# A change to a kernel

A Trainium2 kernel in Tile. Each change is traced through the code before it is run; then its result is given, and at the end why.

## The inputs

From the reference program:

~~~python
D_MODEL = 1024
BATCH = 1
SEQ = 2048
DEPTH = 2
GRID_W = 64
CTX_LEN = 256
ROPE_THETA = 10000.0
Q_BLOCK = 128
EPS = 1e-6
A_HEADS = 8
A_NOPE = 64
A_ROPE = 32
A_V = 64
A_Q_RANK = 384
A_KV_RANK = 256
A_WIDTH = A_HEADS * A_V
A_SCALE = (A_NOPE + A_ROPE) ** -0.5
B_HEADS = 8
B_KV_HEADS = 2
B_GROUP = B_HEADS // B_KV_HEADS
B_HD = 64
B_WIDTH = B_HEADS * B_HD
B_SCALE = B_HD ** -0.5
EVEN_WIDTH = A_WIDTH + B_WIDTH
EVEN_SPLITS = [A_Q_RANK, A_KV_RANK, A_ROPE, A_WIDTH,
               B_HEADS * B_HD, B_KV_HEADS * B_HD, B_KV_HEADS * B_HD, B_WIDTH]
EVEN_IN = sum(EVEN_SPLITS)
C_CHUNK = 128
C_GROUPS = 8
C_WIDTH = 1024
C_GROUP_W = C_WIDTH // C_GROUPS
ODD_IN = 3 * C_WIDTH
N_EVEN = (DEPTH + 1) // 2
N_ODD = DEPTH // 2
DEEPNORM_ALPHA = (2 * DEPTH) ** 0.25
DEEPNORM_BETA = (8 * DEPTH) ** -0.25
kernel_name = 'hybrid_mla_gqa_gmlp_prefix_dit'
_drawn_inputs = setup_inputs
def setup_inputs(seed: int = 0) -> dict:
    key = jax.random.key(seed)
    ks = iter(jax.random.split(key, 32))
    D = D_MODEL
    def nrm(shape, scale):
        return jax.random.normal(next(ks), shape, jnp.float32) * scale
    def gain(shape):
        return 1.0 + nrm(shape, 0.05)
    return {
        'x': nrm((BATCH, SEQ, D), 1.0),
        'c': nrm((BATCH, D), 1.0),
        'ctx': nrm((BATCH, CTX_LEN, D), 1.0),
        'c_ctx': nrm((D,), 1.0),
        'e_w_mod': nrm((N_EVEN, D, 3 * D), D ** -0.5),
        'e_b_mod': nrm((N_EVEN, 3 * D), 0.02),
        'e_w_in': nrm((N_EVEN, D, EVEN_IN), D ** -0.5),
        'e_a_q_norm': gain((N_EVEN, A_Q_RANK)),
        'e_a_kv_norm': gain((N_EVEN, A_KV_RANK)),
        'e_a_w_uq': nrm((N_EVEN, A_Q_RANK, A_HEADS * (A_NOPE + A_ROPE)), A_Q_RANK ** -0.5),
        'e_a_w_ukv': nrm((N_EVEN, A_KV_RANK, A_HEADS * (A_NOPE + A_V)), A_KV_RANK ** -0.5),
        'e_b_q_norm': gain((N_EVEN, B_HD)),
        'e_b_k_norm': gain((N_EVEN, B_HD)),
        'e_w_out': nrm((N_EVEN, EVEN_WIDTH, D), EVEN_WIDTH ** -0.5 * DEEPNORM_BETA),
        'e_ln_g': gain((N_EVEN, D)),
        'e_ln_b': nrm((N_EVEN, D), 0.02),
        'o_w_mod': nrm((N_ODD, D, 3 * D), D ** -0.5),
        'o_b_mod': nrm((N_ODD, 3 * D), 0.02),
        'o_w_in': nrm((N_ODD, D, ODD_IN), D ** -0.5),
        'o_v_ln_g': gain((N_ODD, C_WIDTH)),
        'o_v_ln_b': nrm((N_ODD, C_WIDTH), 0.02),
        'o_w_s': nrm((N_ODD, C_GROUPS, C_CHUNK, C_CHUNK), C_CHUNK ** -0.5),
        'o_b_s': 1.0 + nrm((N_ODD, C_GROUPS, C_CHUNK), 0.02),
        'o_w_out': nrm((N_ODD, C_WIDTH, D), C_WIDTH ** -0.5 * DEEPNORM_BETA),
        'o_ln_g': gain((N_ODD, D)),
        'o_ln_b': nrm((N_ODD, D), 0.02),
    }
def setup_inputs(seed=0):
    import zlib
    import numpy as np
    out = dict(_drawn_inputs(seed))
    spreads = {}
    factors = {'ctx': 8.0,
     'c_ctx': 4.175,
     'e_b_mod': 8.0,
     'e_a_q_norm': 8.0,
     'e_a_kv_norm': 8.0,
     'e_a_w_uq': 5.875,
     'e_b_q_norm': 8.0,
     'e_b_k_norm': 8.0,
     'e_ln_b': 2.789,
     'o_b_mod': 5.175,
     'o_v_ln_g': 7.101,
     'o_v_ln_b': 8.0,
     'o_b_s': 8.0,
     'o_ln_b': 2.811}
    for name, (base, spread) in spreads.items():
        noise = np.random.default_rng([zlib.crc32(name.encode()), seed]).standard_normal(out[name].shape)
        drawn = base * np.exp(spread * noise) if base else spread * noise
        out[name] = __import__('jax').numpy.asarray(drawn.astype(out[name].dtype))
    for name, factor in factors.items():
        out[name] = (out[name] * factor).astype(out[name].dtype)
    return out
~~~

## The kernel

This version passes the check below. Parts that the changes do not touch are left out, as marked.

~~~python
# ... lines 1 to 3 stand in the diff
import concourse.bacc as bacc
import concourse.bass as bass
import concourse.tile as tile
from concourse import mybir
from concourse.bass_utils import run_bass_kernel_spmd
F32 = mybir.dt.float32
F32R = mybir.dt.float32r
AF = mybir.ActivationFunctionType
ALU = mybir.AluOpType
AX = mybir.AxisListType
PSUM = bass.MemoryType.PSUM
P = 128
D = 1024
NK = D // P
SEQ = 2048
CTX = 256
NT = SEQ + CTX
NTT = NT // P
CH = 512
EPS = 1e-6
NH = 8
QR, KVR = 384, 256
NOPE, ROPE, DV = 64, 32, 64
HD = 64
SA = (NOPE + ROPE) ** -0.5
SB = HD ** -0.5
ALPHA = 4 ** 0.25
SHUF_B = [(j + 16) % 32 for j in range(32)]
SHUF_A = [(j // 16) * 16 + (j + 8) % 16 for j in range(32)]
class Env:
    pass
def consts(e):
    nc, I = e.nc, e.ins
    g = e.glob
    e.ident = g.tile([P, P], F32, name="ident")
    nc.sync.dma_start(e.ident, I["ident"])
    e.ones = g.tile([P, P], F32, name="ones")
    nc.vector.memset(e.ones, 1.0)
# ... lines 42 to 50 stand in the diff
    with tc.tile_pool(name="p1c", bufs=1) as cp, tc.tile_pool(name="p1", bufs=2, reuse_waits="tile") as sp, \
            tc.tile_pool(name="p1ps", bufs=1, space=PSUM, reuse_waits="tile") as pp:
        ap = early.enter_context(tc.tile_pool(name="p1a", bufs=2, side="right", reuse_waits="tile"))
        sc = cp.tile([P, NK, 2], F32, name="sc")
        nc.sync.dma_start(sc, I["cc"])
        nc.scalar.activation(sc, sc, AF.Silu)
        bmod = cp.tile([P, 16], F32, name="bmod")
        nc.sync.dma_start(bmod, I["bmod"])
# ... lines 59 to 68 stand in the diff
            src = I["ctxT"] if c < 0 else I["xT"][:, c * CH:(c + 1) * CH]
            src = src.rearrange("(k p) t -> p k t", p=P)
            r = sp.tile([P, 2, CH], F32, name="xr", tag=tag, bufs=bufs)
            nc.sync.dma_start(r[:, :, :CTX if c < 0 else CH], src[:, 2 * kk:2 * kk + 2, :])
            return r
        ring = [("wr", 2), ("wh", 3), ("wl", 3), ("wh", 3), ("wl", 3), ("wh", 3), ("wl", 3), ("wr", 2)]
        mps = pp.tile([P, 16, 2], F32, name="mps", tag="misc", bufs=2)
        for j in range(4):
            ps = pp.tile([P, CH], F32, name="ps", tag="ps", bufs=4)
            for kk in range(4):
                tag, bufs = ring[(4 * j + kk) % 8]
                w = sp.tile([P, 2, CH], F32, name="wr", tag=tag, bufs=bufs)
                nc.sync.dma_start(w, I["e_w_mod"].rearrange("(k p) f -> p k f", p=P)[:, 2 * kk:2 * kk + 2, j * CH:(j + 1) * CH])
                for k in range(2):
                    nc.tensor.matmul(ps[:2, :], lhsT=sc[:, 2 * kk + k, :], rhs=w[:, k, :],
                                     start=kk + k == 0, stop=kk + k == 4)
            mrow = ap.tile([2, CH], F32, name="mrow", tag="sq", bufs=4)
            nc.scalar.activation(mrow, ps[:2, :], AF.Copy)
            for i in range(4):
                nc.tensor.transpose(mps[:, 4 * j + i, :], mrow[:, i * P:(i + 1) * P], e.ident[:2, :2])
            if j == 2:
                raw = {(c, kk): raws(c, kk, "xl", 9) for c in (-1, 0) for kk in range(4)}
        md = cp.tile([P, 2, 16], F32, name="md")
# ... lines 92 to 98 stand in the diff
                n *= s
            nc.sync.dma_start(w[:, :n], src)
            h = sp.tile([P, 1024], F32R, name="wh", tag="wh", bufs=3)
            l = sp.tile([P, 1024], F32R, name="wl", tag="wl", bufs=3)
            nc.gpsimd.tensor_scalar(out=h[:, :n], in0=w[:, :n], scalar1=1.0, scalar2=0.0, op0=ALU.mult, op1=ALU.add)
            nc.vector.tensor_tensor(out=l[:, :n], in0=w[:, :n], in1=h[:, :n].bitcast(F32), op=ALU.subtract)
            if len(shape) == 3:
                return tuple(t[:, :n].rearrange("p (a b) -> p a b", a=shape[1]) for t in (h, l))
            return tuple(t[:, :n].rearrange("p (a b c) -> p a b c", a=shape[1], b=shape[2]) for t in (h, l))
        def acts(c):
            n = CTX if c < 0 else CH
            pool, bufs = (ap, 4) if c < 0 else (sp, 9)
            tag = "xc" if c < 0 else "x"
            ci = 1 if c < 0 else 0
            H, L = [], []
            for kk in range(4):
                r = raw[c, kk] if (c, kk) in raw else raws(c, kk)
                h = pool.tile([P, 2, n], F32R, name="xh", tag=tag + "h", bufs=bufs)
                l = pool.tile([P, 2, n], F32R, name="xl", tag=tag + "l", bufs=bufs)
                for k in range(2 * kk, 2 * kk + 2):
                    nc.scalar.activation(r[:, k % 2, :n], r[:, k % 2, :n], AF.Identity, scale=md[:, ci, 8 + k:9 + k],
                                         bias=md[:, ci, k:k + 1])
                nc.gpsimd.tensor_scalar(out=h, in0=r[:, :, :n], scalar1=1.0, scalar2=0.0, op0=ALU.mult, op1=ALU.add)
                nc.vector.tensor_tensor(out=l, in0=r[:, :, :n], in1=h.bitcast(F32), op=ALU.subtract)
                H += [h[:, k, :] for k in range(2)]
                L += [l[:, k, :] for k in range(2)]
            return H, L, n
        def mm3(out, wh, wl, xh, xl, ks):
            n = len(ks)
            for i, k in enumerate(ks):
                nc.tensor.matmul(out, lhsT=wh(k), rhs=xh(k), start=i == 0, stop=False)
                nc.tensor.matmul(out, lhsT=wh(k), rhs=xl(k), start=False, stop=False)
                nc.tensor.matmul(out, lhsT=wl(k), rhs=xh(k), start=False, stop=i == n - 1)
        def gemm(w, x, m=P):
            h, l, n = x
# ... lines 134 to 140 stand in the diff
            m, n = y.shape
            o = sp.tile([P, 2, CH], F32R, name="oo", tag="oo", bufs=3)[:m, :, :n]
            split(e, o[:, 0, :], o[:, 1, :], y)
            nc.sync.dma_start(dst.rearrange("s p t -> p s t"), o.bitcast(F32))
        def rope(t, c, tab, mask):
            m, n = t.shape
            C, S = tab[c]
            s = tmp(m, n, "sq", 4)
            nc.vector.stream_shuffle(s, t, mask=mask)
            nc.gpsimd.tensor_tensor(out=t, in0=t, in1=C[:m], op=ALU.mult)
            nc.vector.tensor_tensor(out=s, in0=s, in1=S[:m], op=ALU.mult)
            nc.vector.tensor_tensor(out=t, in0=t, in1=s, op=ALU.add)
        def tables(name, chunks):
            r = {}
            for c in chunks:
                C = ap.tile([P, CH], F32, name="tc", tag="tc", bufs=2)
                S = ap.tile([P, CH], F32, name="ts", tag="ts", bufs=2)
                nc.sync.dma_start(C, I["cos" + name][:, c * CH:(c + 1) * CH])
# ... lines 159 to 187 stand in the diff
                n = ps.shape[1]
# ... lines 189 to 199 stand in the diff
                n = ps.shape[1]
                a = n // P
                t = tmp(P, n, "t", 6)
                nc.scalar.activation(t, ps, AF.Copy)
                pt = pp.tile([P, CH], F32, name="pt", tag="misc", bufs=2)
                for i in range(a):
                    nc.tensor.transpose(pt[:, i * P:(i + 1) * P], t[:, i * P:(i + 1) * P], e.ident)
                vt = ap.tile([P, 4, 2, 2, DV], F32R, name="vt", tag="vt", bufs=3)
                src = pt.rearrange("p (a g d) -> p a g d", a=4, g=2)[:, :a]
                split(e, vt[:, :a, :, 0, :], vt[:, :a, :, 1, :], src)
# ... lines 210 to 215 stand in the diff
                    ps = gemm(w, X[c])
# ... lines 217 to 224 stand in the diff
            ts, sqs, C2 = {}, {}, {}
            for j in range(2):
                w = weights(I["w1"][6 + j], [P, NK, P])
                for c in xs:
                    ps = gemm(w, X[c])
                    n = ps.shape[1]
                    sq, t = tmp(P, n, "sq", 4), tmp(P, n, "t", 6)
                    nc.scalar.activation(sq, ps, AF.Square)
                    nc.scalar.activation(t, ps, AF.Copy, scale=gkv[:, j:j + 1])
                    ts[c, j] = t
                    if j == 0:
# ... lines 236 to 258 stand in the diff
                for j in range(4):
                    ps = pp.tile([P, CH], F32, name="ps", tag="ps", bufs=4)[:, :n]
# ... lines 261 to 266 stand in the diff
                for a in range(n // P):
                    ps = pp.tile([P, CH], F32, name="ps", tag="ps", bufs=4)
                    mm3(ps, lambda k: C2[c, k][0][:, a * P:(a + 1) * P], lambda k: C2[c, k][1][:, a * P:(a + 1) * P],
                        lambda k: wv[0][:, k, :], lambda k: wv[1][:, k, :], range(2))
                    vt = ap.tile([P, NH, 2, DV], F32R, name="va", tag="vt", bufs=3)
# ... lines 272 to 277 stand in the diff
                for c in qs:
                    ps = gemm(w, X[c])
                    sq, t = tmp(P, CH, "sq", 4), tmp(P, CH, "t", 6)
                    nc.scalar.activation(sq, ps, AF.Square)
                    nc.scalar.activation(t, ps, AF.Copy, scale=gq[:, j:j + 1])
                    if j == 0:
                        sqs[c] = sq
                    else:
# ... lines 286 to 305 stand in the diff
                    query_norms()
                for i in range(2):
                    for c in qs:
                        cs = slice(c * CH, (c + 1) * CH)
                        ps = pp.tile([P, CH], F32, name="ps", tag="ps", bufs=4)
                        mm3(ps, lambda k: w[0][:, i, k, :], lambda k: w[1][:, i, k, :],
                            lambda k: C3[c, k][0], lambda k: C3[c, k][1], range(3))
                        if s < 2:
                            j = 2 * s + i
                            put(ps, e.QN[:, j * P:(j + 1) * P, cs])
                        else:
                            t = tmp(P, CH, "t", 6)
# ... lines 318 to 351 stand in the diff
        g += [e.kp.tile([P, 2, CH], F32R, name="q", tag="q", bufs=2) for u in range(2)]
    else:
        g += [e.carry.tile([P, 4, CH], F32R, name="xc", tag="xc", bufs=1)]
    r, i = Ring(), 0
    r.groups = []
    for t in g:
        n = t.shape[1] // 2
        r.groups.append((i, n, t.rearrange("p (k s) t -> p k s t", s=2)))
        r += [(t[:, 2 * k, :], t[:, 2 * k + 1, :]) for k in range(n)]
        i += n
    return r
class Ring(list):
    pass
def z_load(e, b, group, queue=None):
    i, n, t = group
    cs = slice(b * CH, (b + 1) * CH)
    q = queue or e.nc.sync
    t = t.bitcast(F32)
    q.dma_start(t[:, :, 1, :], e.O[i * P:(i + n) * P, cs].rearrange("(k p) t -> p k t", p=P))
    for u in range(2):
        r = e.R1[2 * i:2 * (i + n), cs].rearrange("(k u) t -> u k t", u=2)[u]
        q.dma_start(t[u * DV:(u + 1) * DV, :, 0, :], r.partition_broadcast(DV))
# ... lines 374 to 386 stand in the diff
    K = e.kp.tile([P, 2, NT], F32R, name="k", tag="k", bufs=2)
    V = e.kp.tile([P, NTT, P], F32R, name="v", tag="v", bufs=2)
    if h < NH:
        load(e, K[:NOPE], e.KA[:, h * NOPE:(h + 1) * NOPE, :].rearrange("s p t -> p s t"))
        load(e, K[NOPE:NOPE + ROPE], e.KR.rearrange("s p t -> p s t"))
        load(e, V, e.VA[h])
    else:
        g = (h - NH) // 4
        for u in range(2):
            load(e, K[u * HD:(u + 1) * HD], e.KB[:, g * HD:(g + 1) * HD, :].rearrange("s p t -> p s t"))
        load(e, V, e.VB[g])
    return [K[:, i, :] for i in range(2)], V
def queries(e, h, g):
    cs = slice(g * CH, (g + 1) * CH)
# ... lines 401 to 410 left out
def attention(e):
    nc, tc = e.nc, e.tc
    SC, EC = 768, 768
    LAG, LEAD, EGAP = 3, 6, 2.25
    with tc.tile_pool(name="atc", bufs=1, reuse_waits="tile") as cp, \
            tc.tile_pool(name="at", bufs=2, reuse_waits="tile") as sp, \
            tc.tile_pool(name="atps", bufs=1, space=PSUM, reuse_waits="tile") as pp:
        e.sums = cp.tile([P, SEQ // P, 2 * NH], F32, name="sums")
        e.parts = cp.tile([P, SEQ // P, 2 * NH, 3], F32, name="parts")
        NG = SEQ // CH
        work = [(h, g) for h in range(2 * NH) for g in range(NG)]
        kv, qs, prs, stats, pts = {}, {}, {}, {}, {}
        acc, gates = {}, {}
        kv[0], qs[0] = e.first
        def score(n, c):
# ... lines 426 to 436 left out
            js = slice(j * P, (j + 1) * P)
# ... lines 438 to 450 left out
            if c == 2:
                nc.vector.tensor_reduce(out=stats[n][:, 3:4], in_=stats[n][:, 0:3], axis=AX.X, op=ALU.max, negate=True)
        def expo(n, c):
            i, j = divmod(n, 4)
            h, g = work[i]
            x = prs[n][:, c * EC:(c + 1) * EC]
            nc.scalar.activation(x, x, AF.Exp, bias=stats[n][:, 3:4], accum_out=e.parts[:, 4 * g + j, h, c:c + 1])
        def turn(s):
            i, t = divmod(s, NTT)
            pt = pp.tile([P, CH], F32, name="pt", tag="pt", bufs=3)
            for j in range(4):
                nc.tensor.transpose(pt[:, j * P:(j + 1) * P], prs[4 * i + j][:, t * P:(t + 1) * P], e.ident)
            ph = sp.tile([P, CH], F32R, name="ph", tag="ph", bufs=LAG + 2)
            pl = sp.tile([P, CH], F32R, name="pl", tag="pl", bufs=LAG + 2)
# ... lines 465 to 472 stand in the diff
        def mul(s):
            i, t = divmod(s, NTT)
            h, g = work[i]
            if t == 0:
                gates[i] = sp.tile([P, CH], F32, name="gt", tag="gt", bufs=2)
                nc.sync.dma_start(gates[i][:DV], e.G[h * DV:(h + 1) * DV, g * CH:(g + 1) * CH])
                acc[i] = pp.tile([P, CH], F32, name="o", tag="o", bufs=1)
            for u, p in enumerate(pts.pop(s)):
                nc.tensor.matmul(acc[i], lhsT=kv[h][1][:, t, :], rhs=p, start=t + u == 0, stop=t + u == NTT)
            if t == NTT - 1:
                ob = sp.tile([P, CH], F32, name="ob", tag="ob", bufs=2)
                o = acc.pop(i)
                nc.scalar.activation(ob[:DV], o[DV:], AF.Copy)
                nc.vector.tensor_tensor(out=ob[:DV], in0=o[:DV], in1=ob[:DV], op=ALU.add)
                (nc.vector if i >= len(work) - NG else nc.gpsimd).tensor_tensor(out=ob[:DV], in0=ob[:DV], in1=gates.pop(i)[:DV], op=ALU.mult)
                (nc.scalar if i == len(work) - 1 else nc.sync).dma_start(e.O[h * DV:(h + 1) * DV, g * CH:(g + 1) * CH], ob[:DV])
        def recip(b):
            qs = slice(4 * b, 4 * b + 4)
            nc.vector.tensor_reduce(out=e.sums[:, qs, :], in_=e.parts[:, qs], axis=AX.X, op=ALU.add)
            nc.vector.reciprocal(e.sums[:, qs, :], e.sums[:, qs, :])
            rp = pp.tile([P, CH], F32, name="rp", tag="pt", bufs=3)
# ... lines 494 to 497 left out
            cs = slice(b * CH, (b + 1) * CH)
# ... lines 499 to 518 left out
        for k in range(NK):
            units.append((end - (NG - 1) * NTT + 4 * k + 12, 5, lambda k: z_split(e, e.Z[0][k], sp.tile([P, CH], F32, name="zt", tag="zt", bufs=2), True), k))
        for u in sorted(units, key=lambda u: u[:2]):
            u[2](*u[3:])
def phase3(e):
    nc, tc, I = e.nc, e.tc, e.ins
    NB = SEQ // CH
    with tc.tile_pool(name="p3", bufs=2, reuse_waits="tile") as sp, \
            tc.tile_pool(name="p3c", bufs=1, reuse_waits="tile") as cp, \
            tc.tile_pool(name="p3ps", bufs=1, space=PSUM, reuse_waits="tile") as pp:
        def row(src, name):
            t = cp.tile([P, D], F32, name=name)
            nc.sync.dma_start(t, src.partition_broadcast(P))
            return t
        def column(src, name):
            t = cp.tile([P, NK], F32, name=name)
# ... lines 535 to 542 stand in the diff
                nc.gpsimd.tensor_scalar(out=C[n], in0=C[n], scalar1=ALPHA, scalar2=0.0, op0=ALU.mult, op1=ALU.add)
            mg, mb = column(I["rows"][0], "mg"), column(I["rows"][1], "mb")
            sh, s1 = column(e.M[1], "sh"), column(e.M[2], "s1")
            nc.vector.tensor_scalar(out=s1, in0=s1, scalar1=1.0, scalar2=None, op0=ALU.add)
            nc.vector.tensor_tensor(out=mg, in0=mg, in1=s1, op=ALU.mult)
            nc.vector.tensor_tensor(out=mb, in0=mb, in1=s1, op=ALU.mult)
            nc.vector.tensor_tensor(out=mb, in0=mb, in1=sh, op=ALU.add)
            C["mg"], C["mb"] = mg, mb
        def late_constants():
            C["vg"], C["vb"] = row(I["rows"][2], "vg"), row(I["rows"][3], "vb")
            C["bs"] = cp.tile([P, 8], F32, name="bs")
            nc.sync.dma_start(C["bs"], I["bs"])
            C["wsh"] = cp.tile([P, 8, P], F32R, name="wsh")
            C["wsl"] = cp.tile([P, 8, P], F32R, name="wsl")
            w = sp.tile([P, 8, P], F32, name="w", tag="w", bufs=2)
            nc.sync.dma_start(w, I["wsT"])
# ... lines 559 to 571 stand in the diff
            view = src.rearrange("(k p) f -> p k f", p=P)
            for cc in range(2):
                cs = slice(c0 + cc * CH, c0 + (cc + 1) * CH)
                ps = [pp.tile([P, CH], F32, name="acc", tag="acc", bufs=6) for t in range(4)]
                def mul(t, kk, w):
                    ts = slice(t * P, (t + 1) * P)
                    for k in range(2):
                        h, l = X[2 * kk + k]
                        first, last = kk + k == 0, kk + k == 4
                        nc.tensor.matmul(ps[t], lhsT=h[:, ts], rhs=w[0][:, k, :], start=first, stop=False)
                        nc.tensor.matmul(ps[t], lhsT=h[:, ts], rhs=w[1][:, k, :], start=False, stop=False)
                        nc.tensor.matmul(ps[t], lhsT=l[:, ts], rhs=w[0][:, k, :], start=False, stop=last)
                    if kk == 3:
# ... lines 585 to 599 left out
        def stats(x):
            st = sp.tile([P, 2, 6], F32, name="st", tag="st", bufs=2)
            for i in range(2):
                nc.vector.bn_stats(st[:, i, :], x[:, i * CH:(i + 1) * CH])
            mv = sp.tile([P, 2], F32, name="mv", tag="mv", bufs=2)
            nc.vector.bn_aggr(mv, st)
            nc.scalar.activation(mv[:, 1:2], mv[:, 1:2], AF.Sqrt, bias=e.eps)
            nc.vector.reciprocal(mv[:, 1:2], mv[:, 1:2])
            return mv[:, 0:1], mv[:, 1:2]
        def norm(x, g, b):
            m, r = stats(x)
            nc.vector.scalar_tensor_tensor(out=x, in0=x, scalar=m, in1=g, op0=ALU.subtract, op1=ALU.mult)
# ... lines 612 to 619 stand in the diff
                nc.vector.tensor_tensor(out=y, in0=ps, in1=C["gate_e"][:, cs], op=ALU.mult)
                nc.vector.scalar_tensor_tensor(out=xr[t][:, cs], in0=xr[t][:, cs], scalar=ALPHA, in1=y, op0=ALU.mult, op1=ALU.add)
                if cc == 1:
                    m, r = stats(xr[t])
                    nc.vector.tensor_scalar(out=xr[t], in0=xr[t], scalar1=m, scalar2=r, op0=ALU.subtract, op1=ALU.mult)
            token_major(Z, I["e_w_out"], 0, evac, halfway, b == 0, pre)
            if b == 0:
                constants()
            for k in range(NK):
                pt = pp.tile([P, CH], F32, name="tp", tag="tp", bufs=2)
                for t in range(4):
                    nc.tensor.transpose(pt[:, t * P:(t + 1) * P], xr[t][:, k * P:(k + 1) * P], e.ident)
                y = tmp("y", 3)
                nc.scalar.activation(y, pt, AF.Identity, scale=C["mg"][:, k:k + 1], bias=C["mb"][:, k:k + 1])
                split(e, *X[k], y)
        def odd_in(b, X, Z, T, v):
# ... lines 636 to 659 left out
            for j in range(16):
                w = weights(I["wug"][j], NK)
                ps = pp.tile([P, CH], F32, name="acc", tag="acc", bufs=6)
# ... lines 663 to 684 left out
                if 4 <= j < 8:
                    nc.gpsimd.tensor_tensor(out=T[:, j - 4, :], in0=T[:, j - 4, :], in1=C["eg"], op=ALU.mult)
                    nc.gpsimd.tensor_tensor(out=T[:, j - 4, :], in0=T[:, j - 4, :], in1=C["eb"], op=ALU.add)
            gated(7, st)
            return U
        def odd_split(U, Z):
            for u, z in zip(U, Z):
                split(e, *z, u)
        def odd_out(b, Z, T):
            xr = [T[:, t, :] for t in range(4)]
            def evac(t, cc, ps):
                cs = slice(cc * CH, (cc + 1) * CH)
                y = tmp("y", 3)
                nc.vector.tensor_tensor(out=y, in0=ps, in1=C["gate_o"][:, cs], op=ALU.mult)
                nc.vector.tensor_tensor(out=xr[t][:, cs], in0=xr[t][:, cs], in1=y, op=ALU.add)
                if cc == 1:
# ... lines 701 to 710 stand in the diff
        for b in range(NB):
            U = odd_in(b, X, Z, T, V)
            if b + 1 < NB:
                even_out(b + 1, Z, Z, V, lambda: odd_split(U, X))
            else:
                odd_split(U, X)
            odd_out(b, X, T)
            X, Z, T, V = Z, X, V, T
def scratch(e):
    tc = e.tc
    e.KA = tc.dram_tile([2, NH * NOPE, NT], F32, name="KA")
    e.KR = tc.dram_tile([2, ROPE, NT], F32, name="KR")
    e.KB = tc.dram_tile([2, P, NT], F32, name="KB")
# ... lines 724 to 728 left out
    e.G = tc.dram_tile([D, SEQ], F32, name="G")
    e.O = tc.dram_tile([D, SEQ], F32, name="O")
    e.R1 = tc.dram_tile([2 * NH, SEQ], F32, name="R1")
    e.M = tc.dram_tile([4, D], F32, name="M")
def program(nc, ins, out, upto=9):
    e = Env()
    e.nc, e.ins, e.out = nc, ins, out
    with tile.TileContext(nc) as tc:
        e.tc = tc
        scratch(e)
        with tc.tile_pool(name="glob", bufs=1) as g, ExitStack() as stay:
# ... lines 740 to 746 left out
            with tc.tile_pool(name="carry", bufs=1, reuse_waits="tile") as e.carry:
# ... lines 748 to 753 left out
def rope_tables(d_rot, reps):
    f4 = np.float32
    half = d_rot // 2
# ... lines 757 to 759 left out
    C = np.zeros((d_rot, SEQ), f4)
    S = np.zeros((d_rot, SEQ), f4)
# ... lines 762 to 770 left out
def layout(a):
# ... lines 772 to 781 left out
    r["w1"] = tiles(w[:, cols])
# ... lines 783 to 786 left out
    bones = np.zeros((P, P), f4)
# ... lines 788 to 790 left out
    sel = np.zeros((P, 5, 9), f4)
# ... lines 792 to 819 left out
def kernel(**inputs):
# ... lines 821 to 823 left out
    ins = {k: nc.dram_tensor("in_" + k, v.shape, F32, kind="ExternalInput").ap() for k, v in r.items()}
# ... lines 825 to 828 left out
~~~

## The check

Each version is built for the chip and then run in the instruction-level simulator with its race detector on. The run must end, and the outputs must be finite and agree with the reference within bounds. A version can fail by a data race, a semaphore race, a deadlock, NaN or inf, wrong values, a read of memory that it has not written, or a refusal by the build. The simulator fills memory that was never written with NaN and refuses most reads of bytes that still belong to an earlier tile. Tile gives a tile its slot at its first write; tiles of one tag take their slots in the order in which the code first writes them, while other ready work may be reordered; a deadlock over slots is found when the kernel is built.

## Change 1, to the kernel above

~~~diff
--- before.py
+++ after.py
@@ -1,3 +1,4 @@
+import itertools
 import math
 from contextlib import ExitStack
 import numpy as np
@@ -42,9 +43,13 @@
     e.eps = g.tile([P, 1], F32, name="eps")
     nc.vector.memset(e.eps, EPS)
     e.rq = g.tile([P, SEQ // P, 9], F32, name="rq")
-def split(e, h, l, src):
-    e.nc.scalar.activation(h, src, AF.Copy)
-    e.nc.vector.tensor_tensor(out=l, in0=src, in1=h.bitcast(F32), op=ALU.subtract)
+def split(e, h, l, src, pool=False):
+    if pool:
+        e.nc.gpsimd.tensor_scalar(out=h, in0=src, scalar1=1.0, scalar2=0.0, op0=ALU.mult, op1=ALU.add)
+        e.nc.gpsimd.tensor_tensor(out=l, in0=src, in1=h.bitcast(F32), op=ALU.subtract)
+    else:
+        e.nc.scalar.activation(h, src, AF.Copy)
+        e.nc.vector.tensor_tensor(out=l, in0=src, in1=h.bitcast(F32), op=ALU.subtract)
 def phase1(e):
     nc, tc, I = e.nc, e.tc, e.ins
     early = ExitStack()
@@ -59,10 +64,20 @@
         gains = cp.tile([P, 7], F32, name="gains")
         nc.sync.dma_start(gains, I["gains"])
         gq, gkv, gbq, gbk = gains[:, 0:3], gains[:, 3:5], gains[:, 5:6], gains[:, 6:7]
-        bones = cp.tile([P, P], F32, name="bones")
-        nc.sync.dma_start(bones, I["bones"])
-        sel = cp.tile([P, 5, 9], F32, name="sel")
-        nc.sync.dma_start(sel, I["sel"])
+        def exact(shape, name, src):
+            t = ap.tile(shape, F32, name=name + "0", tag="sq", bufs=4)
+            nc.sync.dma_start(t, src)
+            r = cp.tile(shape, F32R, name=name)
+            nc.scalar.activation(r, t, AF.Copy)
+            return r
+        bones = exact([P, P], "bones", I["bones"])
+        ones = cp.tile([P, P], F32R, name="ones")
+        nc.scalar.activation(ones, e.ones, AF.Copy)
+        pick = cp.tile([P, 2, 2], F32, name="pick")
+        nc.vector.memset(pick, 0.0)
+        for i in range(2):
+            nc.vector.memset(pick[:, i, i:i + 1], 1.0)
+        sel = exact([P, 5, 9], "sel", I["sel"])
         nrm = cp.tile([9, 1], F32, name="nrm")
         nc.sync.dma_start(nrm, I["nrm"])
         def raws(c, kk, tag="xr", bufs=2):
@@ -92,7 +107,11 @@
         for c in range(2):
             nc.vector.tensor_tensor(out=md[:, c, :], in0=mps[:, :, c], in1=bmod, op=ALU.add)
         nc.vector.tensor_scalar(out=md[:, :, 8:], in0=md[:, :, 8:], scalar1=1.0, scalar2=None, op0=ALU.add)
+        aside, rate = [], 0
         def weights(src, shape):
+            for f in aside[:rate]:
+                f()
+            del aside[:rate]
             w = sp.tile([P, 1024], F32, name="wr", tag="wr", bufs=2)
             n = 1
             for s in shape[1:]:
@@ -134,7 +153,15 @@
             ps = pp.tile([P, CH], F32, name="ps", tag="ps", bufs=4)
             mm3(ps[:m, :n], lambda k: w[0][:, k, :m], lambda k: w[1][:, k, :m],
                 lambda k: h[k], lambda k: l[k], range(NK))
+            if n == CH:
+                flush()
             return ps[:m, :n]
+        queue = []
+        def flush():
+            now = queue[:]
+            queue.clear()
+            for f in now:
+                f()
         def tmp(m, n, tag, bufs=2):
             return (ap if tag == "sq" else sp).tile([P, CH], F32, name=tag, tag=tag, bufs=bufs)[:m, :n]
         def put(y, dst):
@@ -159,29 +186,67 @@
                 nc.sync.dma_start(S, I["sin" + name][:, c * CH:(c + 1) * CH])
                 r[c] = (C, S)
             return r
-        def rnorm(sq, lhs, n, width):
+        def halves(sq):
+            n = sq.shape[1]
+            o = sp.tile([P, 2, CH], F32R, name="oq", tag="oo", bufs=3)[:, :, :n]
+            nc.scalar.activation(o[:, 0, :], sq, AF.Copy)
+            nc.gpsimd.tensor_tensor(out=o[:, 1, :], in0=sq, in1=o[:, 0, :].bitcast(F32), op=ALU.subtract)
+            return o
+        def join(out, lhs, o, first=True, last=True):
+            for i in range(2):
+                nc.tensor.matmul(out, lhsT=lhs, rhs=o[:, i, :], start=first and i == 0, stop=last and i == 1,
+                                 skip_group_check=True)
+        def rnorm(o, lhs, n, width):
             ss = pp.tile([P, CH], F32, name="ss", tag="misc", bufs=2)
-            for i, s in enumerate(sq):
-                nc.tensor.matmul(ss[:, :n], lhsT=lhs, rhs=s, start=i == 0, stop=i == len(sq) - 1)
+            join(ss[:, :n], lhs, o)
             r = tmp(P, n, "sq", 4)
             nc.scalar.activation(r, ss[:, :n], AF.Sqrt, scale=1.0 / width, bias=e.eps)
             nc.vector.reciprocal(r, r)
             return r
         def koff(c):
             return 0 if c < 0 else CTX + c * CH
+        def later_rows(r0):
+            acc, bias = {}, []
+            def add(r, k):
+                src = I["e_w_mod"][:, 2 * D:] if r == 0 else I["o_w_mod"][:, (r - 1) * D:r * D]
+                w = sp.tile([P, D], F32, name="wr", tag="xr", bufs=2)
+                nc.sync.dma_start(w, src[k * P:(k + 1) * P, :])
+                if k == 0:
+                    acc[r] = [ap.tile([P, CH], F32, name="acc", tag="xc" + "hl"[r % 2], bufs=4) for i in range(2)]
+                for i in range(2):
+                    a, x = acc[r][i], w[:, i * CH:(i + 1) * CH]
+                    if k == 0:
+                        nc.vector.tensor_scalar(out=a, in0=x, scalar1=sc[:, k, 0:1], scalar2=None, op0=ALU.mult)
+                    else:
+                        nc.vector.scalar_tensor_tensor(out=a, in0=x, scalar=sc[:, k, 0:1], in1=a, op0=ALU.mult, op1=ALU.add)
+            def finish():
+                for i in range(2):
+                    b = sp.tile([2, CH], F32, name="mb", tag="t", bufs=6)
+                    cs = slice(i * CH, (i + 1) * CH)
+                    nc.sync.dma_start(b, I["bmod_later"][r0:r0 + 2, cs])
+                    ps = pp.tile([P, CH], F32, name="rows", tag="misc", bufs=2)
+                    for u in range(2):
+                        nc.tensor.matmul(ps[:2, :], lhsT=pick[:, u, :], rhs=acc[r0 + u][i], start=u == 0, stop=u == 1)
+                    nc.vector.tensor_tensor(out=b, in0=ps[:2, :], in1=b, op=ALU.add)
+                    nc.gpsimd.dma_start(e.M[r0:r0 + 2, cs], b)
+            return [lambda r=r, k=k: add(r, k) for r in (r0, r0 + 1) for k in range(NK)] + [lambda: queue.append(finish)]
         for half in range(2):
             xs = [-1, 0, 1] if half == 0 else [2, 3]
             qs = [c for c in xs if c >= 0]
             X = {c: acts(c) for c in xs}
             tab = tables("B", qs)
-            ssq = {c: pp.tile([P, CH], F32, name="ssq", tag="ssq", bufs=2) for c in qs}
-            def gate(j):
-                w = weights(I["w1"][11 + j], [P, NK, P])
+            def gates(js):
+                w = {}
                 for c in qs:
-                    ps = gemm(w, X[c])
-                    t = tmp(P, CH, "t", 6)
-                    nc.scalar.activation(t, ps, AF.Silu)
-                    nc.sync.dma_start(e.G[j * P:(j + 1) * P, c * CH:(c + 1) * CH], t)
+                    for j in js:
+                        if j not in w:
+                            w[j] = weights(I["w1"][11 + j], [P, NK, P])
+                        ps = gemm(w[j], X[c])
+                        t = tmp(P, CH, "t", 6)
+                        nc.scalar.activation(t, ps, AF.Silu)
+                        nc.sync.dma_start(e.G[j * P:(j + 1) * P, c * CH:(c + 1) * CH], t)
+                        yield
+            gate = itertools.chain(*(gates(js) for js in ((0,), (1,), (2,), (3,), (4,), (5,), (6, 7))))
             w = weights(I["w1"][0], [P, NK, P])
             for c in xs:
                 ps = gemm(w, X[c])
@@ -189,11 +254,13 @@
                 sq, t = tmp(P, n, "sq", 4), tmp(P, n, "t", 6)
                 nc.scalar.activation(sq, ps, AF.Square)
                 nc.scalar.activation(t, ps, AF.Copy, scale=gbk)
-                r = rnorm([sq], bones, n, HD)
-                nc.vector.tensor_tensor(out=t, in0=t, in1=r, op=ALU.mult)
-                if c >= 0:
-                    rope(t, c, tab, SHUF_B)
-                put(t, e.KB[:, :, koff(c):koff(c) + n])
+                def finish(c=c, n=n, o=halves(sq), t=t, tab=tab):
+                    r = rnorm(o, bones, n, HD)
+                    nc.vector.tensor_tensor(out=t, in0=t, in1=r, op=ALU.mult)
+                    if c >= 0:
+                        rope(t, c, tab, SHUF_B)
+                    put(t, e.KB[:, :, koff(c):koff(c) + n])
+                queue.append(finish)
             w = weights(I["w1"][1], [P, NK, P])
             for c in xs:
                 ps = gemm(w, X[c])
@@ -210,6 +277,9 @@
                 t0 = koff(c) // P
                 for g in range(2):
                     nc.sync.dma_start(e.VB[g, :, t0:t0 + a, :], vt[:, :a, g].rearrange("p a s d -> p a (s d)").bitcast(F32))
+            if half == 1:
+                aside, rate = later_rows(2), 2
+            ssq = {c: pp.tile([P, CH], F32, name="ssq", tag="ssq", bufs=2) for c in qs}
             for j in range(4):
                 w = weights(I["w1"][2 + j], [P, NK, P])
                 for c in qs:
@@ -217,8 +287,7 @@
                     sq, t = tmp(P, CH, "sq", 4), tmp(P, CH, "t", 6)
                     nc.scalar.activation(sq, ps, AF.Square)
                     nc.scalar.activation(t, ps, AF.Copy, scale=gbq)
-                    nc.tensor.matmul(ssq[c][:9, :], lhsT=sel[:, j, :], rhs=sq, start=j == 0, stop=False,
-                                     skip_group_check=True)
+                    queue.append(lambda c=c, j=j, o=halves(sq): join(ssq[c][:9, :], sel[:, j, :], o, j == 0, False))
                     rope(t, c, tab, SHUF_B)
                     put(t, e.QB[:, j * P:(j + 1) * P, c * CH:(c + 1) * CH])
             unit = lambda: tuple(ap.tile([P, CH], F32R, name="c" + q, tag="c" + q, bufs=6) for q in "hl")
@@ -236,23 +305,16 @@
                         sqs[c] = sq
                     else:
                         nc.gpsimd.tensor_tensor(out=sqs[c], in0=sqs[c], in1=sq, op=ALU.add)
-                        r = rnorm([sqs[c]], e.ones, n, KVR)
-                        for i in range(2):
-                            t = ts[c, i]
-                            nc.vector.tensor_tensor(out=t, in0=t, in1=r, op=ALU.mult)
-                            C2[c, i] = h, l = unit()
-                            split(e, h[:, :n], l[:, :n], t)
-            tab = tables("A", qs)
-            w = weights(I["wkr"], [P, NK, ROPE])
-            for c in xs:
-                ps = gemm(w, X[c], ROPE)
-                n = ps.shape[1]
-                t = tmp(ROPE, n, "t", 6)
-                nc.scalar.activation(t, ps, AF.Copy)
-                if c >= 0:
-                    rope(t, c, tab, SHUF_A)
-                put(t, e.KR[:, :, koff(c):koff(c) + n])
-            gate(0)
+                        def finish(c=c, n=n, o=halves(sqs[c])):
+                            r = rnorm(o, ones, n, KVR)
+                            for i in range(2):
+                                t = ts[c, i]
+                                nc.vector.tensor_tensor(out=t, in0=t, in1=r, op=ALU.mult)
+                                C2[c, i] = h, l = unit()
+                                split(e, h[:, :n], l[:, :n], t)
+                        queue.append(finish)
+            next(gate)
+            next(gate)
             wk = weights(I["ukvn"], [P, 2, 4 * P])
             for c in xs:
                 n = CTX if c < 0 else CH
@@ -261,6 +323,7 @@
                     mm3(ps, lambda k: wk[0][:, k, j * P:(j + 1) * P], lambda k: wk[1][:, k, j * P:(j + 1) * P],
                         lambda k: C2[c, k][0][:, :n], lambda k: C2[c, k][1][:, :n], range(2))
                     put(ps, e.KA[:, j * P:(j + 1) * P, koff(c):koff(c) + n])
+                next(gate)
             wv = weights(I["ukvv"], [P, 2, CH])
             for c in xs:
                 n = CTX if c < 0 else CH
@@ -272,6 +335,27 @@
                     split(e, vt[:, :, 0, :], vt[:, :, 1, :], ps.rearrange("p (h d) -> p h d", h=NH))
                     nc.sync.dma_start(e.VA[:, :, koff(c) // P + a, :].rearrange("h p d -> p h d"),
                                       vt.rearrange("p h s d -> p h (s d)").bitcast(F32))
+                next(gate)
+            tab = tables("A", qs)
+            w = sp.tile([P, NK, ROPE], F32, name="wr", tag="wr", bufs=2)
+            nc.sync.dma_start(w, I["wkr"])
+            hl = sp.tile([P, NK, 2, ROPE], F32R, name="wh", tag="wh", bufs=3)
+            split(e, hl[:, :, 0, :], hl[:, :, 1, :], w)
+            for c in xs:
+                xh, xl, n = X[c]
+                ps = pp.tile([P, CH], F32, name="ps", tag="ps", bufs=4)[:, :n]
+                for k in range(NK):
+                    for x in (xh, xl):
+                        nc.tensor.matmul(ps[:2 * ROPE], lhsT=hl[:, k].rearrange("p s d -> p (s d)"), rhs=x[k],
+                                         start=k == 0 and x is xh, stop=k == NK - 1 and x is xl)
+                if n == CH:
+                    flush()
+                t = tmp(ROPE, n, "t", 6)
+                nc.scalar.activation(t, ps[ROPE:2 * ROPE], AF.Copy)
+                nc.vector.tensor_tensor(out=t, in0=ps[:ROPE], in1=t, op=ALU.add)
+                if c >= 0:
+                    rope(t, c, tab, SHUF_A)
+                put(t, e.KR[:, :, koff(c):koff(c) + n])
             C3 = {}
             for j in range(3):
                 w = weights(I["w1"][8 + j], [P, NK, P])
@@ -286,20 +370,23 @@
                         nc.gpsimd.tensor_tensor(out=sqs[c], in0=sqs[c], in1=sq, op=ALU.add)
                     C3[c, j] = unit()
                     split(e, *C3[c, j], t)
+                    if j == 2:
+                        sqs[c] = halves(sqs[c])
             def query_norms():
                 for c in qs:
-                    nc.tensor.matmul(ssq[c][:9, :], lhsT=sel[:, 4, :], rhs=sqs[c], start=False, stop=True,
-                                     skip_group_check=True)
+                    join(ssq[c][:9, :], sel[:, 4, :], sqs[c], False, True)
                     rr = ap.tile([9, CH], F32, name="rr", tag="sq", bufs=4)
                     nc.scalar.activation(rr, ssq[c][:9, :], AF.Sqrt, scale=nrm, bias=e.eps[:9])
-                    rp = pp.tile([P, 4, 9], F32, name="rp", tag="misc", bufs=2)
-                    for i in range(4):
-                        nc.tensor.transpose(rp[:, i, :], rr[:, i * P:(i + 1) * P], e.ident[:9, :9])
-                    rt = sp.tile([P, 4, 9], F32, name="rqt", tag="rqt", bufs=1)
-                    nc.vector.reciprocal(rt, rp)
-                    nc.vector.tensor_scalar(out=e.rq[:, 4 * c:4 * c + 4, 0:8], in0=rt[:, :, 0:8], scalar1=SB, scalar2=None, op0=ALU.mult)
-                    nc.vector.tensor_scalar(out=e.rq[:, 4 * c:4 * c + 4, 8:9], in0=rt[:, :, 8:9], scalar1=SA, scalar2=None, op0=ALU.mult)
-            gate(1)
+                    def finish(c=c, rr=rr):
+                        rp = pp.tile([P, 4, 9], F32, name="rp", tag="misc", bufs=2)
+                        for i in range(4):
+                            nc.tensor.transpose(rp[:, i, :], rr[:, i * P:(i + 1) * P], e.ident[:9, :9])
+                        rt = sp.tile([P, 4, 9], F32, name="rqt", tag="rqt", bufs=1)
+                        nc.vector.reciprocal(rt, rp)
+                        nc.vector.tensor_scalar(out=e.rq[:, 4 * c:4 * c + 4, 0:8], in0=rt[:, :, 0:8], scalar1=SB, scalar2=None, op0=ALU.mult)
+                        nc.vector.tensor_scalar(out=e.rq[:, 4 * c:4 * c + 4, 8:9], in0=rt[:, :, 8:9], scalar1=SA, scalar2=None, op0=ALU.mult)
+                    queue.append(finish)
+            next(gate)
             for s in range(3):
                 w = weights(I["uq"][s], [P, 2, 3, P])
                 if s == 1:
@@ -318,34 +405,18 @@
                             nc.scalar.activation(t, ps, AF.Copy)
                             rope(t, c, tab, SHUF_A)
                             put(t, e.QP[:, i * P:(i + 1) * P, cs])
+                    flush()
             if half == 1:
+                for f in aside:
+                    f()
+                flush()
                 early.close()
                 e.kp = e.stay.enter_context(tc.tile_pool(name="kv", bufs=2, side="right", reuse_waits="tile"))
-            for j in range(8):
-                if j > 1:
-                    gate(j)
-                if half == 1 and j == 3:
+            else:
+                aside, rate = later_rows(0), 3
+            for i, _ in enumerate(gate):
+                if half == 1 and i == 1:
                     e.first = keys(e, 0), queries(e, 0, 0)
-                r = 2 * half + j // 4
-                src = I["e_w_mod"][:, 2 * D:] if r == 0 else I["o_w_mod"][:, (r - 1) * D:r * D]
-                if j % 4 == 0:
-                    acc = sp.tile([P, D], F32, name="acc", tag="oo", bufs=3)
-                for k in range(j % 4 * 2, j % 4 * 2 + 2):
-                    w = sp.tile([P, D], F32, name="wr", tag="xr", bufs=2)
-                    nc.sync.dma_start(w, src[k * P:(k + 1) * P, :])
-                    if k == 0:
-                        nc.vector.tensor_scalar(out=acc, in0=w, scalar1=sc[:, k, 0:1], scalar2=None, op0=ALU.mult)
-                    else:
-                        nc.vector.scalar_tensor_tensor(out=acc, in0=w, scalar=sc[:, k, 0:1], in1=acc, op0=ALU.mult, op1=ALU.add)
-                if j % 4 == 3:
-                    for i in range(2):
-                        cs = slice(i * CH, (i + 1) * CH)
-                        ps = pp.tile([P, CH], F32, name="mr", tag="misc", bufs=2)
-                        nc.tensor.matmul(ps[:1, :], lhsT=e.ones[:, 0:1], rhs=acc[:, cs], start=True, stop=True)
-                        b = sp.tile([1, CH], F32, name="mb", tag="t", bufs=6)
-                        nc.sync.dma_start(b, I["bmod_later"][r:r + 1, cs])
-                        nc.vector.tensor_tensor(out=b, in0=ps[:1, :], in1=b, op=ALU.add)
-                        nc.sync.dma_start(e.M[r:r + 1, cs], b)
 def ring(e, last):
     g = [e.kp.tile([P, 8, CH], F32R, name="k", tag="k", bufs=2), e.kp.tile([P, 4, CH], F32R, name="v", tag="v", bufs=2)]
     if last:
@@ -374,13 +445,8 @@
 def z_split(e, hl, z, pool=False):
     nc = e.nc
     h, l = hl
-    if pool:
-        nc.gpsimd.tensor_tensor(out=z, in0=l.bitcast(F32), in1=h.bitcast(F32), op=ALU.mult)
-        nc.gpsimd.tensor_scalar(out=h, in0=z, scalar1=1.0, scalar2=0.0, op0=ALU.mult, op1=ALU.add)
-        nc.gpsimd.tensor_tensor(out=l, in0=z, in1=h.bitcast(F32), op=ALU.subtract)
-    else:
-        nc.vector.tensor_tensor(out=z, in0=l.bitcast(F32), in1=h.bitcast(F32), op=ALU.mult)
-        split(e, h, l, z)
+    (nc.gpsimd if pool else nc.vector).tensor_tensor(out=z, in0=l.bitcast(F32), in1=h.bitcast(F32), op=ALU.mult)
+    split(e, h, l, z, pool)
 def load(e, dst, src):
     e.nc.sync.dma_start(dst.bitcast(F32), src)
 def keys(e, h):
@@ -465,8 +531,7 @@
             if t % 9 == 8 and i < len(work) - NG:
                 pf = sp.tile([P, CH], F32, name="pf", tag="pf", bufs=2)
                 nc.scalar.activation(pf, pt, AF.Copy)
-                nc.gpsimd.tensor_scalar(out=ph, in0=pf, scalar1=1.0, scalar2=0.0, op0=ALU.mult, op1=ALU.add)
-                nc.gpsimd.tensor_tensor(out=pl, in0=pf, in1=ph.bitcast(F32), op=ALU.subtract)
+                split(e, ph, pl, pf, True)
             else:
                 split(e, ph, pl, pt)
             pts[s] = (ph, pl)
@@ -535,8 +600,6 @@
             nc.sync.dma_start(t, src.rearrange("(k p) -> p k", p=P))
             return t
         C = {}
-        def early_constants():
-            C["gate_e"] = row(e.M[0], "gate_e")
         def constants():
             C["eg"], C["eb"] = row(I["rows"][0], "eg"), row(I["rows"][1], "eb")
             for n in ("eg", "eb"):
@@ -559,13 +622,18 @@
             split(e, C["wsh"], C["wsl"], w)
             C["gate_o"] = row(e.M[3], "gate_o")
             C["og"], C["ob"] = row(I["rows"][4], "og"), row(I["rows"][5], "ob")
-        def weights(src, a, hl=None):
-            w = sp.tile([P, 1024], F32, name="w", tag="w", bufs=2)
+        def wtile(q):
+            return sp.tile([P, 1024], F32R if q else F32, name="w" + q, tag="w" + q, bufs=3 if q else 2)
+        def weights(src, a, hl=None, w=None, pool=False):
+            w = w or wtile("")
             nc.sync.dma_start(w.rearrange("p (a b) -> p a b", a=a), src)
-            h, l = hl or (sp.tile([P, 1024], F32R, name="w" + q, tag="w" + q, bufs=3) for q in "hl")
+            h, l = hl or (wtile(q) for q in "hl")
             with tc.high_priority():
-                split(e, h, l, w)
+                split(e, h, l, w, pool)
             return tuple(t.rearrange("p (a b) -> p a b", a=a) for t in (h, l))
+        def residual(b, T, q):
+            for t in range(4):
+                q.dma_start(T[:, t, :], I["x"][(4 * b + t) * P:(4 * b + t + 1) * P, :])
         def tmp(tag, bufs=2):
             return sp.tile([P, CH], F32, name=tag, tag=tag, bufs=bufs)
         def token_major(X, src, c0, evac, halfway=None, stagger=False, pre=()):
@@ -612,8 +680,8 @@
             nc.vector.scalar_tensor_tensor(out=x, in0=x, scalar=r, in1=b, op0=ALU.mult, op1=ALU.add)
         def even_out(b, Z, X, T, halfway=None, stagger=False, pre=()):
             xr = [T[:, t, :] for t in range(4)]
-            for t in range(4):
-                (nc.gpsimd if b else nc.sync).dma_start(xr[t], I["x"][(4 * b + t) * P:(4 * b + t + 1) * P, :])
+            if b:
+                residual(b, T, nc.gpsimd)
             def evac(t, cc, ps):
                 cs = slice(cc * CH, (cc + 1) * CH)
                 y = tmp("y", 3)
@@ -701,10 +769,16 @@
                     norm(xr[t], C["og"], C["ob"])
                     nc.gpsimd.dma_start(e.out[(4 * b + t) * P:(4 * b + t + 1) * P, :], xr[t])
             token_major(Z, I["o_w_out"], 0, evac, stagger=b == NB - 1)
-        pre = [weights(I["e_w_out"].rearrange("(k p) f -> p k f", p=P)[:, 2 * kk:2 * kk + 2, :CH], 2) for kk in range(2)]
+        w, h = ([wtile(q) for i in range(2)] for q in ("", "h"))
+        ge, T = (sp.tile(x, F32, name=n, bufs=1) for n, x in (("gate_e", [P, D]), ("t", [P, 4, D])))
+        l = [wtile("l") for i in range(2)]
+        pre = [weights(I["e_w_out"].rearrange("(k p) f -> p k f", p=P)[:, 2 * kk:2 * kk + 2, :CH], 2, (h[kk], l[kk]), w[kk], True)
+               for kk in range(2)]
+        C["gate_e"] = ge
+        nc.sync.dma_start(ge, e.M[0].partition_broadcast(P))
+        residual(0, T, nc.sync)
+        V = sp.tile([P, 4, D], F32, name="v", bufs=1)
         A, B = e.Z[0], ring(e, True)
-        early_constants()
-        T, V = (cp.tile([P, 4, D], F32, name=n) for n in "tv")
         even_out(0, A, B, T, pre=pre)
         late_constants()
         X, Z = B, A
~~~

### Trace

1. Hunks in order.
 - `import itertools`.
 - `split` gains `pool=`, a GpSimd route for both halves.
 - `exact` stages `bones` and `sel` in `ap` tag `sq`, then copies them to F32R. `ones` and `pick` [P,2,2] are new.
 - `weights` first runs and deletes `aside[:rate]`.
 - `gemm` calls `flush()` when n == 512.
 - `halves` (tag `oo`, 3 slots), `join`, and a new `rnorm`.
 - `later_rows`: tags `xr`, `xch`/`xcl`, `t`, PSUM `misc`, DRAM `e.M`.
 - `gates` becomes a generator.
 - K norm, QB sums, C2 and query norms become queued closures. `ssq` is allocated later.
 - `wkr` becomes one 64-column stationary tile.
 - At the end of a half, aside work replaces the old modulation loop that wrote `e.M` rows 0 to 3.
 - `z_split`, `turn`: the pool route through `split`.
 - Phase 3: `wtile`, `residual`, `gate_e`, `T` and `V` move to `sp`.

2. Pool route of `split`. Its sources are `z`, `pf` and `w`, all SBUF tiles. The Trainium skill's PSUM page bars GpSimd from PSUM; in `turn` the PSUM tile `pt` reaches `pf` first, by `nc.scalar.activation(pf, pt, AF.Copy)`. No illegal operand.

3. `oo` slots in the QB loop. Does a queued `halves` tile block? The order is halves A, put B, next `gemm` flushes `join` on A, halves C, put D. D needs a free slot, and A's reader is already earlier in the code. In the `w1[0]` loop, o(-1) is read in the flush at c=0, before o(0) is allocated. Three slots suffice.

4. `t` slots in C2. Half 0 holds 3 + 3 = 6. `finish(-1)` and `finish(0)` run at the gemms of c=0 and c=1; `finish(1)` runs in the gemm inside the first `next(gate)`, before that gate's `tmp(..., "t", 6)`. The ring never needs a seventh tile early.

5. PSUM: `ps` 4 + `misc` 2 + `ssq` 2 = 8 banks. `join` puts `start` only on the first matmul at j == 0 and `stop` on `sel[:, 4, :]`, and each `ssq` tile has its own bank, so no other group clears its bits there.

6. `wkr`: `hl` [P,8,2,32] gives 64 columns; rows 0–31 are the high product and 32–63 the low. ScalarE copies `ps[ROPE:2 * ROPE]` to `t`, then VectorE adds `ps[:ROPE]` and `t`: one PSUM input, legal.

7. Gate count per half. `gates((j,))` yields once per c, so single groups 0 to 5 give 12 yields and (6, 7) gives 4, 16 in all. Half 0 takes `next` 2 + 3 (wk, three xs) + 3 (wv) + 1 before `uq` = 9: gates 0, 1, 2, 3 complete, and gate 4 at c=0. Seven yields remain. Each lands after the C2 closures that its flush should run.

8. Who writes `e.M`? The removed loop wrote `e.M[r:r + 1, cs]` for r = 2·half + j//4, so rows 0 and 1 came from half 0. Now only the inner `finish` of `later_rows` writes, via `nc.gpsimd.dma_start(e.M[r0:r0 + 2, cs], b)`. It runs only after the last list item, `lambda: queue.append(finish)`, has run and a flush follows. The list has 2 × NK = 16 adds plus that item: 17 entries.

9. Draining `later_rows(2)`. It is bound in half 1 at rate 2, and `for f in aside: f()` then `flush()` runs every remaining entry before `early.close()`. Rows 2 and 3 are written whatever the count.

10. Draining `later_rows(0)`. It is bound in the `else:` after half 0's `uq` loop, at rate 3. Does it empty before `if half == 1: aside, rate = later_rows(2), 2` replaces the list? Only a `weights` call removes entries.
 - Half 0 remainder: gate 4 c=1 finds `w[4]` already loaded, no call. Gate 5 c=0 calls: entries 0–2 run. Gate 5 c=1: none. Group (6,7) at c=0 calls for 6 (entries 3–5) and for 7 (entries 6–8). At c=1: none.
 - Half 1: `acts` and `tables` call none, and building the gate chain runs nothing. `weights(I["w1"][0]...)` runs entries 9–11; `weights(I["w1"][1]...)` runs entries 12–14.
 - Then the rebinding is reached, ahead of the `w1[2 + j]` loop.
 Five calls × 3 = 15 of 17.

11. Could entries 15 and 16 run otherwise? Entry 15 is `add(1, 7)`; entry 16 appends `finish` for r0 = 0. The rebinding makes `aside` name a new list, and no other name holds the old one. `flush` reads only `queue`, which never received that closure. The tail loop in half 1 walks the new list. So the matmuls through `pick` for rows 0 and 1, and the DMA to `e.M[0:2]`, are never emitted.

12. Readers of those rows. Phase 3 issues `nc.sync.dma_start(ge, e.M[0].partition_broadcast(P))`, and `constants` reads `column(e.M[1], "sh")`. `e.M` is a DRAM tile `[4, D]`; the printed code writes it only through `later_rows`, which leaves rows 0 and 1 without a writer. The old writer `nc.sync.dma_start(e.M[r:r + 1, cs], b)` is gone. The load of `ge` therefore takes 1024 values that no instruction wrote, on every schedule. They would then reach `y` through `C["gate_e"]`.

13. Remaining places. `acc` tiles in `xch`/`xcl` are [P,512] fp32, equal in size to the context tiles, whose last reader, the `wkr` loop, precedes the first `add`. `pick[:, i, i:i + 1]` places row u correctly. In half 1, keys start at i == 1, after `early.close()`, and later gates use only `sp` and PSUM tags. `T` and `V` keep distinct tags `T` and `V` by variable name. Nothing here is met with certainty before step 12.

14. Forecast. The finding is independent of schedule: `e.M` rows 0 and 1 lose their writer because 15 of 17 deferred entries run. The first event is phase 3's read of never-written DRAM for `gate_e`. NaN further along would be a consequence of that read, so the unwritten read ranks ahead of E.

Verdict before the run: it reads memory that it has not written, or goes out of bounds (chance of passing: 4 in 100).

### Result

The version produced NaN or inf.

~~~text
NonfiniteError: M_68 has 131072 nan elements, 100%
~~~

## Trying a fix

Steps 10 to 12 found this: `M_68` is likely the tile named "M", and 131072 = 128 × 1024 matches the `gate_e` broadcast of unwritten `e.M[0]`. The remaining two entries must run before `later_rows(2)` replaces the list; a drain there needs no call count.

~~~diff
--- before.py
+++ after.py
@@ -279,4 +279,6 @@
                     nc.sync.dma_start(e.VB[g, :, t0:t0 + a, :], vt[:, :a, g].rearrange("p a s d -> p a (s d)").bitcast(F32))
             if half == 1:
+                for f in aside:
+                    f()
                 aside, rate = later_rows(2), 2
             ssq = {c: pp.tile([P, CH], F32, name="ssq", tag="ssq", bufs=2) for c in qs}
~~~

The drain runs `add(1, 7)` and queues `finish`, which the first 512-column `gemm` of the QB loop flushes, so `e.M[0:2]` is written. Each `acc` tag takes two tiles per list, four of four slots in all; `finish` uses short-lived `t` and `misc` tiles after their earlier readers. Row 1 gains its writer too. The remaining risk is a phase 3 fault that the NaN hid. Chance of passing: 90 in 100.

The patched version passed the check.

The pass confirms that the two left-over entries were what was missing. The patch cures the fault: rows 0 and 1 of `e.M` are now written, whatever the number of `weights` calls. It gives up only the pacing of those two entries, which are called together ahead of the QB loop. The second list was already drained in full. The patched version was not run on a chip.

## Why change 1 failed

The deciding rule comes from the code: rebinding a name discards what the old list still holds, and a result whose writer only an entry still in it would queue is then never written. Before the change the loop over `j` wrote each row of `e.M` within its own half, so nothing was carried over. A chip would be harmed: it would use whatever the DRAM held as the gate and shift rows.

The trace in hindsight. The forecast had the cause right. Steps 10 to 12 decided it, and they hold on recount.

Step 14 is false in "so the unwritten read ranks ahead of E", and the verdict with it: the result is NaN, and no separate refusal of the unwritten read came before it. That ranking was a guess about the checker.

The failing run settles for row 0 whether a left-out line might write it: none did. For row 1 the message says nothing, and the printed code is the evidence; the pass of the patched version agrees with it.

Step 13 is false in "by variable name": `T` is unpacked from a generator, and both tiles carry `name=`. In `row`, tiles that live together in a pool of one buffer all have the variable `t` and are told apart by `name` alone. That the two tags are distinct still holds. The patched version showed no second fault.

To carry over. When work is moved into a list that later calls drain a few entries at a time, count the entries against the calls made before the name is rebound, and check that the last entry, on which the write of the result depends, is reached; or run what is left before the rebinding, which needs no count.
